# A change to a kernel

A Trainium2 kernel in Tile. Each change is traced through the code before it is run; then its result is given, and at the end why.

## The inputs

From the reference program:

~~~python
D_MODEL = 1024
BATCH = 1
SEQ = 2048
DEPTH = 1
HEAD_DIM = 64
HEADS_PER_GROUP = 8
ATTN_GROUPS = ((128, 1), (512, 4), (2048, 16))
N_GROUPS = len(ATTN_GROUPS)
N_ATTN_HEADS = N_GROUPS * HEADS_PER_GROUP
ATTN_WIDTH = HEADS_PER_GROUP * HEAD_DIM
QKV_WIDTH = N_GROUPS * 3 * ATTN_WIDTH
BLOCK = 128
POOL_WINDOWS = (2, 4, 8, 16)
POOL_GROUPS = len(POOL_WINDOWS)
POOL_WIDTH = D_MODEL // 2
PGW = POOL_WIDTH // POOL_GROUPS
NUM_BUCKETS = 32
MAX_DISTANCE = 2048
EPS = 1e-6
SPLIT_SIZES = (QKV_WIDTH, ATTN_WIDTH, POOL_WIDTH, POOL_WIDTH, D_MODEL, D_MODEL)
SPLIT_POINTS = (QKV_WIDTH,
                QKV_WIDTH + ATTN_WIDTH,
                QKV_WIDTH + ATTN_WIDTH + POOL_WIDTH,
                QKV_WIDTH + ATTN_WIDTH + 2 * POOL_WIDTH,
                QKV_WIDTH + ATTN_WIDTH + 2 * POOL_WIDTH + D_MODEL)
IN_WIDTH = QKV_WIDTH + ATTN_WIDTH + 2 * POOL_WIDTH + 2 * D_MODEL
kernel_name = "hybrid_dilated_attn_pool_gated_block"
def setup_inputs(seed: int = 0) -> dict:
    key = jax.random.key(seed)
    ks = jax.random.split(key, 14)
    f32 = jnp.float32
    nrm = lambda k, shape, s: (jax.random.normal(k, shape, f32) * s).astype(f32)
    return {
        "x": nrm(ks[0], (BATCH, SEQ, D_MODEL), 1.0),
        "c": nrm(ks[1], (BATCH, D_MODEL), 1.0),
        "norm_g": 1.0 + nrm(ks[2], (DEPTH, D_MODEL), 0.05),
        "w_ada": nrm(ks[3], (DEPTH, D_MODEL, 3 * D_MODEL), 0.5 * D_MODEL ** -0.5),
        "b_ada": nrm(ks[4], (DEPTH, 3 * D_MODEL), 0.01),
        "w_in": nrm(ks[5], (DEPTH, D_MODEL, IN_WIDTH), D_MODEL ** -0.5),
        "pool_w": nrm(ks[6], (DEPTH, POOL_GROUPS, PGW, PGW), PGW ** -0.5),
        "pool_scale": 1.0 + nrm(ks[7], (DEPTH, POOL_WIDTH), 0.1),
        "w_attn_br": nrm(ks[8], (DEPTH, ATTN_WIDTH, D_MODEL), ATTN_WIDTH ** -0.5),
        "w_pool_br": nrm(ks[9], (DEPTH, POOL_WIDTH, D_MODEL), POOL_WIDTH ** -0.5),
        "w_out": nrm(ks[10], (DEPTH, D_MODEL, D_MODEL), D_MODEL ** -0.5),
        "rel_bias": nrm(ks[11], (NUM_BUCKETS, N_ATTN_HEADS), 0.5),
        "final_g": 1.0 + nrm(ks[12], (D_MODEL,), 0.05),
    }
def setup_inputs(seed=0):
    import zlib
    import numpy as np
    out = dict(_drawn_inputs(seed))
    spreads = {}
    factors = {'norm_g': 3.259, 'b_ada': 8.0}
    for name, (base, spread) in spreads.items():
        noise = np.random.default_rng([zlib.crc32(name.encode()), seed]).standard_normal(out[name].shape)
        drawn = base * np.exp(spread * noise) if base else spread * noise
        out[name] = __import__('jax').numpy.asarray(drawn.astype(out[name].dtype))
    for name, factor in factors.items():
        out[name] = (out[name] * factor).astype(out[name].dtype)
    return out
~~~

## The kernel

This version passes the check below.

~~~python
from contextlib import ExitStack
from itertools import chain, islice
import numpy as np
import concourse.bass as bass
import concourse.tile as tile
from concourse import mybir
from concourse.masks import make_identity
from concourse._compat import with_exitstack
F32 = mybir.dt.float32
F32R = mybir.dt.float32r
AF = mybir.ActivationFunctionType
ALU = mybir.AluOpType
AX = mybir.AxisListType
PSUM = bass.MemoryType.PSUM
DRAM = bass.MemoryType.DRAM
P = 128
S = 2048
D = 1024
HALF = 1024
KC = D // P
NH = 8
EPS = 1e-6
NEG = -1e30
OFF_Z, OFF_U, OFF_ZP, OFF_GA, OFF_GP = 4608, 5120, 5632, 6144, 7168
WINS = (2, 4, 8, 16)
STEP = (1, 4, 8)
NHIST = (1, 4, 8)
GORDER = (1, 2, 0)
PAD = 16
FW = 383
RW = 132
NBIG = 34
def buckets():
    n = np.arange(S + 1)
    nf = np.maximum(n, 1).astype(np.float32)
    large = 16 + (np.log(nf / np.float32(16)) / np.float32(np.log(S / 16)) * np.float32(16)).astype(np.int32)
    return np.where(n < 16, n, np.minimum(large, 31))
def bucket_table():
    bucket = buckets()
    tab = np.zeros((33, 3, FW), np.float32)
    for g in range(3):
        for s in range(FW):
            e = 255 - s
            if 0 <= e <= (128, 128, 256)[g] and (g < 2 or e % 2 == 0):
                tab[bucket[e * STEP[g]], g, s] = 1.0
            else:
                tab[32, g, s] = NEG
    return tab
def prev_masks():
    k, q = np.arange(P)[:, None], np.arange(P)[None]
    return np.concatenate([k > q, (k + q) % 2 == 1], axis=1).astype(np.float32)
def stream():
    seq = []
    for hp in range(4):
        for g in GORDER:
            b = g * 1536 + hp * P
            seq += [("in", b + 512, "col"), ("in", b, "col"), ("in", b + 1024, "col")]
    seq += [("in", OFF_U + c * P, "col") for c in range(4)]
    seq += [("in", OFF_ZP + c * P, "col") for c in range(4)]
    for off, br in ((OFF_GP, "pbr"), (OFF_GA, "abr")):
        if br == "abr":
            seq += [("in", OFF_Z + c * P, "col") for c in range(4)]
        for u in range(4):
            seq += [("in", off + u * 256, "col"), (br, u * 256, "wide0"), ("in", off + u * 256 + P, "col")]
    seq += [("out", n * 256, k) for n in range(4) for k in ("wide0", "wide1")]
    return seq
def pack_weights(w):
    res = []
    for src, c0, kind in stream():
        a = w[src].reshape(-1, P, w[src].shape[1])
        if kind == "col":
            a = a[:, :, c0:c0 + P]
        else:
            k0 = 4 * int(kind[-1])
            a = a[k0:k0 + 4, :, c0:c0 + 256]
        res.append(a.transpose(1, 0, 2).reshape(P, 1024))
    return np.stack(res)
def tview(ap, g, t):
    if g == 0:
        return ap[:, t * P:(t + 1) * P]
    if g == 1:
        n, r = divmod(t, 4)
        return ap[:, 512 * n + r:512 * (n + 1):4]
    return ap[:, t::8]
def by_tile(ap, g):
    return ap if g == 0 else ap.rearrange("p (i r) -> p r i", r=STEP[g])
def kslot(g, t):
    if g == 1:
        n, r = divmod(t, 4)
        return r * 256 + n * P
    return t * P
def run(*gens):
    for g in gens:
        for _ in g:
            pass
def weave(main, n_main, side, n_side, skip=0):
    done = 0
    for i, _ in enumerate(main):
        while i >= skip and done < (i + 1 - skip) * n_side // (n_main - skip):
            done += 1
            next(side, None)
def mixed(main, side):
    for _ in main:
        next(side, None)
        yield
@with_exitstack
def block_kernel(ctx: ExitStack, tc: tile.TileContext, x, cols, b_gate, w_ada, wpk, pool_w, rel_bias, final_g, onehot,
                 cntw, prevs, out):
    nc = tc.nc
    const = ctx.enter_context(tc.tile_pool(name="const", bufs=1))
    big = ctx.enter_context(tc.tile_pool(name="big", bufs=NBIG))
    wp = ctx.enter_context(tc.tile_pool(name="wp", bufs=1))
    att = ctx.enter_context(tc.tile_pool(name="att", bufs=2))
    sm = ctx.enter_context(tc.tile_pool(name="sm", bufs=4))
    dram = ctx.enter_context(tc.tile_pool(name="dram", bufs=1, space=DRAM))
    ps_mm = ctx.enter_context(tc.tile_pool(name="ps_mm", bufs=2, space=PSUM))
    ps_qk = ctx.enter_context(tc.tile_pool(name="ps_qk", bufs=2, space=PSUM))
    ps_t = ctx.enter_context(tc.tile_pool(name="ps_t", bufs=1, space=PSUM))
    ps_o = ctx.enter_context(tc.tile_pool(name="ps_o", bufs=1, space=PSUM))
    et = mybir.EngineType
    start = ExitStack()
    start.enter_context(tc.manual_schedule(engines={et.PE, et.SP, et.DVE, et.Activation, et.Pool}))
    cnt = [0]
    pending_stores = []
    freed = []
    def store(dst, src, wait=4):
        pending_stores.append([wait, dst, src])
    def tick(n=1):
        for p in pending_stores:
            p[0] -= n
        freed[:] = [i - 1 for i in freed]
        while freed and freed[0] <= 0:
            freed.pop(0)
            fetch_part()
        while pending_stores and pending_stores[0][0] <= 0:
            _, dst, src = pending_stores.pop(0)
            nc.sync.dma_start(out=dst, in_=src)
    def b4(dtype=F32, name="b", n=HALF):
        cnt[0] += 1
        return big.tile([P, n], dtype, name=f"{name}{cnt[0]}", tag="b")
    def mm():
        return ps_mm.tile([P, HALF], F32, name="mm", tag="mm")
    def tp():
        return ps_t.tile([P, 512], F32, name="tp", tag="tp")
    seq = stream()
    n_blocks = len(seq)
    first_out = n_blocks - 8
    order = (list(range(n_blocks)) + list(range(first_out, n_blocks))) * 2
    raws, parts, state = {}, {}, {"raw": 0, "part": 0, "used": 0}
    def fetch_raw():
        i = state["raw"]
        if i < len(order):
            t = wp.tile([P, HALF], F32, name="wraw", tag="wraw", bufs=2)
            nc.sync.dma_start(out=t, in_=wpk[order[i]])
            raws[i] = t
            state["raw"] += 1
    def fetch_part(copy=nc.vector.tensor_copy):
        i = state["part"]
        if i >= 2 * len(order):
            return
        b, q = divmod(i, 2)
        raw = raws[b][:, q * 512:(q + 1) * 512]
        hi = wp.tile([P, 512], F32R, name="whi", tag="whi", bufs=6)
        lo = wp.tile([P, 512], F32R, name="wlo", tag="wlo", bufs=6)
        copy(out=hi, in_=raw)
        nc.gpsimd.tensor_tensor(out=lo, in0=raw, in1=hi.bitcast(F32), op=ALU.subtract)
        parts[i] = (hi, lo)
        state["part"] += 1
        if q == 1:
            del raws[b]
            fetch_raw()
    def take(kind):
        b = state["used"]
        state["used"] += 1
        assert seq[order[b]][2] == kind, (seq[order[b]], kind)
        n = P if kind == "col" else 256
        res = []
        for q in range(2):
            hi, lo = parts.pop(2 * b + q)
            res += [(hi[:, i:i + n], lo[:, i:i + n]) for i in range(0, 512, n)]
        return res
    def free():
        freed.append(2)
    def split(dst_hi, dst_lo, src, eng=nc.gpsimd):
        nc.scalar.copy(out=dst_hi, in_=src)
        eng.tensor_tensor(out=dst_lo, in0=src, in1=dst_hi.bitcast(F32), op=ALU.subtract)
    def mm3(ps, wparts, mparts, csl=slice(0, P), frees=True):
        nk = len(wparts)
        for k in range(nk):
            whi, wlo = wparts[k][0][:, csl], wparts[k][1][:, csl]
            mhi, mlo = mparts[k]
            for j, (w, m) in enumerate(((whi, mhi), (whi, mlo), (wlo, mhi))):
                for n in range(2):
                    nc.tensor.matmul(ps[:, n * 512:(n + 1) * 512], lhsT=w, rhs=m[:, n * 512:(n + 1) * 512],
                                     start=(k == 0 and j == 0), stop=(k == nk - 1 and j == 2))
            if frees and k in (nk // 2 - 1, nk - 1):
                free()
            tick()
            yield
    ident = const.tile([P, P], F32, name="ident")
    make_identity(nc, ident)
    ones = const.tile([P, P], F32, name="ones")
    nc.vector.memset(ones, 1.0)
    col = const.tile([P, 36], F32, name="col")
    nc.sync.dma_start(out=col, in_=cols)
    c_col, ng_col, bsh_col, bsc_col, psc_col = (col[:, a:b] for a, b in ((0, 8), (8, 16), (16, 24), (24, 32), (32, 36)))
    cw = const.tile([P, 4, 16], F32, name="cw")
    prevm = const.tile([P, 2, P], mybir.dt.bfloat16, name="prevm")
    mhalf = const.tile([P, 1], F32, name="mhalf")
    nc.vector.memset(mhalf, -0.5)
    def load_x(h, p, dst):
        nc.sync.dma_start(out=dst, in_=x[h * HALF + p * P:h * HALF + (p + 1) * P, :])
    def rstd(ssq, eng=nc.vector):
        ms = sm.tile([P, 1], F32, name="ms")
        eng.tensor_scalar(out=ms, in0=ssq, scalar1=1.0 / D, scalar2=EPS, op0=ALU.mult, op1=ALU.add)
        r = sm.tile([P, 1], F32, name="r")
        nc.gpsimd.tensor_tensor(out=r, in0=ms, in1=mhalf, op=ALU.pow)
        return r
    def new_x(h, p):
        xt = b4(name="x")
        load_x(h, p, xt)
        return xt
    def x_norm(xt):
        junk = att.tile([P, D], mybir.dt.bfloat16, name="junk", tag="l", bufs=3)
        ssq = sm.tile([P, 1], F32, name="ssq")
        nc.scalar.activation(out=junk, in_=xt, func=AF.Square, accum_out=ssq)
        r = rstd(ssq, nc.gpsimd)
        nc.vector.tensor_scalar(out=xt, in0=xt, scalar1=r, scalar2=None, op0=ALU.mult)
        return xt
    btab = dram.tile([3, NH, P, 256], F32, name="btab")
    fd = dram.tile([3, NH, FW], F32, name="fd")
    rb = const.tile([33, 24], F32, name="rb")
    nc.vector.memset(rb, 1.0)
    nc.sync.dma_start(out=rb[0:32, :], in_=rel_bias)
    oh = b4(name="oh")
    oh2 = b4(name="oh")
    nc.sync.dma_start(out=oh[0:33, :2 * FW], in_=onehot[:, :2 * FW])
    nc.sync.dma_start(out=oh2[0:33, :FW], in_=onehot[:, 2 * FW:])
    def offset_rows():
        for g in range(3):
            src = oh2[0:33, :FW] if g == 2 else oh[0:33, g * FW:(g + 1) * FW]
            ps = bank(g)
            nc.tensor.matmul(ps[0:NH, :FW], lhsT=rb[:, g * NH:(g + 1) * NH], rhs=src, start=True, stop=True)
            f = b4(name="fs")[:NH, :FW]
            nc.scalar.copy(out=f, in_=ps[0:NH, :FW])
            nc.sync.dma_start(out=fd[g], in_=f)
    def bias_tables():
        for g in GORDER:
            src = bass.AP(tensor=fd.tensor, offset=fd.offset + g * NH * FW + 127, ap=[[FW, NH], [-1, P], [1, 256]])
            nc.sync.dma_start(out=btab[g], in_=src)
    wav = w_ada.rearrange("(k p) n -> p k n", p=P)
    def bank(i):
        if i % 4 < 2:
            return ps_qk.tile([P, 512], F32, name="hp", tag="qk")
        return tp() if i % 4 == 2 else ps_o.tile([P, 512], F32, name="ops", tag="ops")
    def transposed_x(tiles, p0, hp_):
        n = len(tiles) * P
        for k in range(KC):
            ps = bank(k)
            for j, xt in enumerate(tiles):
                nc.tensor.transpose(ps[:, j * P:(j + 1) * P], xt[:, k * P:(k + 1) * P], ident)
            if len(hp_) == k:
                hp_.append((b4(F32R, "hhi"), b4(F32R, "hlo")))
            hi, lo = (t[:, p0 * P:p0 * P + n] for t in hp_[k])
            t = att.tile([P, 512], F32, name="hraw", tag="l", bufs=3)[:, :n]
            nc.scalar.activation(out=t, in_=ps[:, :n], func=AF.Identity, scale=gmul[:, k:k + 1],
                                 bias=shift_c[:, k:k + 1])
            nc.vector.tensor_copy(out=hi, in_=t)
            (nc.gpsimd if k % 2 else nc.vector).tensor_tensor(out=lo, in0=t, in1=hi.bitcast(F32), op=ALU.subtract)
            yield
    xT = [b4(name="xT") for _ in range(KC)]
    def raw_x(q, k):
        ps = bank(k)
        for j in range(4):
            nc.tensor.transpose(ps[:, j * P:(j + 1) * P], xs[4 * q + j][:, k * P:(k + 1) * P], ident)
        nc.scalar.copy(out=xT[k][:, q * 512:(q + 1) * 512], in_=ps)
    shift_c = const.tile([P, KC], F32, name="shift_c")
    scale_c = const.tile([P, KC], F32, name="scale_c")
    gmul = const.tile([P, KC], F32, name="gmul")
    hparts = []
    xs = [new_x(0, p) for p in range(8)]
    def ada_load(b):
        ts = []
        for q in range(4):
            t = b4(name="wada")
            for j in range(2):
                nc.sync.dma_start(out=t.rearrange("p (k j n) -> p k j n", j=2, n=256)[:, :, j, :],
                                  in_=wav[:, 2 * q:2 * q + 2, j * D + b * 256:j * D + b * 256 + 256])
            ts.append(t)
        return ts
    def ada_add(acc, t, k):
        if k == 0:
            nc.vector.tensor_scalar(out=acc, in0=t, scalar1=c_col[:, 0:1], scalar2=None, op0=ALU.mult)
        else:
            nc.vector.scalar_tensor_tensor(out=acc, in0=t, scalar=c_col[:, k:k + 1], in1=acc, op0=ALU.mult, op1=ALU.add)
    def ada_sum(ts, acc, ks):
        for k in ks:
            ada_add(acc, ts[k // 2][:, (k % 2) * 512:(k % 2) * 512 + 512], k)
    def ada_columns(b, acc):
        ps = bank(2 + b % 2)
        for i in range(4):
            nc.tensor.matmul(ps[:, i:i + 1], lhsT=acc[:, i * P:(i + 1) * P], rhs=ones[:, 0:1], start=(i == 0),
                             stop=(i == 3))
        bs = slice(2 * b, 2 * b + 2)
        nc.vector.tensor_tensor(out=scale_c[:, bs], in0=ps[:, 2:4], in1=bsc_col[:, bs], op=ALU.add)
        nc.vector.scalar_tensor_tensor(out=gmul[:, bs], in0=scale_c[:, bs], scalar=1.0, in1=ng_col[:, bs], op0=ALU.add,
                                       op1=ALU.mult)
        nc.vector.tensor_tensor(out=shift_c[:, bs], in0=ps[:, 0:2], in1=bsh_col[:, bs], op=ALU.add)
    def h_chunk(k, eng):
        t = xT[k]
        nc.scalar.activation(out=t, in_=t, func=AF.Identity, scale=gmul[:, k:k + 1], bias=shift_c[:, k:k + 1])
        hi, lo = b4(F32R, "hhi"), b4(F32R, "hlo")
        nc.scalar.copy(out=hi, in_=t)
        eng.tensor_tensor(out=lo, in0=t, in1=hi.bitcast(F32), op=ALU.subtract)
        hparts.append((hi, lo))
    def tile_constants():
        pm = b4(name="pm", n=2 * P)
        nc.sync.dma_start(out=pm, in_=prevs)
        nc.gpsimd.tensor_copy(out=prevm.rearrange("k m q -> k (m q)"), in_=pm)
    def next_h(hp_, tiles):
        for p in range(0, 8, 2):
            for i, _ in enumerate(transposed_x(tiles[p:p + 2], p, hp_)):
                if p and p < 6 and i in (3, 4):
                    x_norm(tiles[p + i - 1])
                yield
            if p < 4:
                tiles += [new_x(1, p + 4), new_x(1, p + 5)]
    kh = [[dram.tile([NHIST[g], P, 2, P], F32, name=f"kh{g}_{q}") for q in range(4)] for g in range(3)]
    vh = [[dram.tile([NHIST[g], P, P], F32, name=f"vh{g}_{q}") for q in range(4)] for g in range(3)]
    attn_d = [dram.tile([P, 4, HALF], F32, name=f"attn_d{h}") for h in range(2)]
    rows = [[dram.tile([HALF, 2, RW], F32, name=f"rows{h}_{q}") for q in range(4)] for h in range(2)]
    ucar = const.tile([P, 4, PAD], F32, name="ucar")
    gate_d = dram.tile([P, D], F32, name="gate_d")
    def first_unit(res):
        g = GORDER[0]
        blocks = [ada_load(0)]
        fetch_raw()
        fetch_raw()
        for b in range(1, 4):
            blocks.append(ada_load(b))
        accs = [b4(name="ada")[:, :512] for _ in range(4)]
        for p in range(6):
            x_norm(xs[p])
        for k in range(2):
            raw_x(0, k)
        x_norm(xs[6])
        ada_sum(blocks[0], accs[0], range(2))
        for k in range(2, 4):
            raw_x(0, k)
        x_norm(xs[7])
        for k in range(4, 8):
            raw_x(0, k)
        offset_rows()
        ada_sum(blocks[0], accs[0], range(2, 8))
        for k in range(8):
            raw_x(1, k)
        ada_columns(0, accs[0])
        for _ in range(6):
            fetch_part()
        ada_sum(blocks[1], accs[1], range(2))
        wts = [take("col") for _ in range(3)]
        kp, qp = mm(), mm()
        vp = [ps_qk.tile([P, 512], F32, name="vp", tag="qk") for _ in range(2)]
        dsts = [[kp[:, :512], kp[:, 512:]], [qp[:, :512], qp[:, 512:]], vp]
        def products(k, bs):
            hhi, hlo = hparts[k]
            for b in bs:
                whi, wlo = wts[b][k]
                for j, (w, m) in enumerate(((whi, hhi), (whi, hlo), (wlo, hhi))):
                    for n in range(2):
                        nc.tensor.matmul(dsts[b][n], lhsT=w, rhs=m[:, n * 512:(n + 1) * 512],
                                         start=(k == 0 and j == 0), stop=(k == KC - 1 and j == 2))
        for b in range(4):
            h_chunk(2 * b, nc.gpsimd if 0 < b < 3 else nc.vector)
            if b < 3:
                ada_sum(blocks[b + 1], accs[b + 1], range(4 if b else 2, 8))
            if b < 2:
                ada_sum(blocks[b + 2], accs[b + 2], range(4))
            h_chunk(2 * b + 1, nc.gpsimd if b < 3 else nc.vector)
            if 0 < b < 3:
                ada_columns(b + 1, accs[b + 1])
            products(2 * b, range(2))
            if b == 0:
                ada_columns(b + 1, accs[b + 1])
            products(2 * b, range(2, 3))
            tick()
            products(2 * b + 1, range(3))
            if b % 2:
                for _ in range(3):
                    free()
            tick()
        tick()
        bias_tables()
        nc.sync.dma_start(out=cw, in_=cntw)
        put_k(0, g, 0, kp, res)
        put_q(g, qp, res)
        vT = res["vT"] = b4(name="vT")
        for n in range(2):
            nc.scalar.copy(out=vT.rearrange("p (r n i) -> p n r i", r=4, n=2)[:, n],
                           in_=vp[n].rearrange("p (i r) -> p r i", r=4))
        load_bias(g, 0, res)
    def by_slot(t, g):
        return t if g == 0 else t.rearrange("p (r i) -> p r i", r=STEP[g])
    def put_k(h, g, hp, ps, res):
        nh = NHIST[g]
        khi, klo = b4(F32R, "khi"), b4(F32R, "klo")
        nc.scalar.copy(out=by_slot(khi, g), in_=by_tile(ps, g))
        nc.vector.tensor_tensor(out=by_slot(klo, g), in0=by_tile(ps, g), in1=by_slot(khi, g).bitcast(F32),
                                op=ALU.subtract)
        if h == 0:
            for i, t in enumerate((khi, klo)):
                if g == 1:
                    src = t.rearrange("p (r n i) -> p r n i", r=4, n=2)[:, :, 1, :]
                else:
                    src = t[:, HALF - nh * P:].rearrange("p (t i) -> p t i", i=P)
                store(kh[g][hp][:, :, i, :].rearrange("t p i -> p t i"), src.bitcast(F32))
        res["k"] = khi, klo
    def put_q(g, ps, res):
        qhi, qlo = b4(F32R, "qhi"), b4(F32R, "qlo")
        nc.scalar.activation(out=by_slot(qhi, g), in_=by_tile(ps, g), func=AF.Copy, scale=0.125)
        nc.vector.scalar_tensor_tensor(out=by_slot(qlo, g), in0=by_tile(ps, g), scalar=0.125,
                                       in1=by_slot(qhi, g).bitcast(F32), op0=ALU.mult, op1=ALU.subtract)
        res["q"] = qhi, qlo
    def load_bias(g, hp, res):
        bt = res["bias"] = att.tile([P, 2, 256], F32, name="bias", tag="bias", bufs=2)
        nc.sync.dma_start(out=bt, in_=btab[g, 2 * hp:2 * hp + 2].rearrange("h q k -> q h k"))
    def unit(h, g, hp, hparts, res):
        ps = mm()
        yield from mm3(ps, take("col"), hparts)
        put_k(h, g, hp, ps, res)
        ps = mm()
        yield from mm3(ps, take("col"), hparts)
        put_q(g, ps, res)
        load_bias(g, hp, res)
        ps = mm()
        yield from mm3(ps, take("col"), hparts)
        vT = res["vT"] = b4(name="vT")
        nc.scalar.copy(out=by_slot(vT, g), in_=by_tile(ps, g))
    def attention(h, g, hp, res):
        ks, qs = res["k"], res["q"]
        v = b4(name="v")
        vcur = [v[:, t * P:(t + 1) * P] for t in range(8)]
        bt = res["bias"]
        edge = lambda t: g == 2 or (g == 1 and t < 4) or (g == 0 and t == 0)
        st = [{} for _ in range(8)]
        if g == 0:
            attnT = b4(name="attnT")
        def prefetch(t):
            if t >= 8:
                return
            d = st[t]
            d["prev"] = None
            if h == 1 and edge(t):
                ht = {0: 0, 1: t % 4, 2: t}[g]
                d["kh"] = att.tile([P, 2, 256], F32R, name="khist", tag="khist", bufs=3)
                nc.sync.dma_start(out=d["kh"][:, :, 0:P].bitcast(F32), in_=kh[g][hp][ht])
                k0 = kslot(g, t)
                for i in range(2):
                    nc.sync.dma_start(out=d["kh"][:, i, P:256].bitcast(F32), in_=ks[i][:, k0:k0 + P].bitcast(F32))
                d["prev"] = att.tile([P, P], F32, name="vhist", tag="vhist", bufs=4)
                nc.sync.dma_start(out=d["prev"], in_=vh[g][hp][ht])
            elif not edge(t):
                d["prev"] = vcur[t - (1, 4)[g]]
        def flip(q):
            ps = tp()
            for t in range(4 * q, 4 * q + 4):
                k0 = kslot(g, t)
                nc.tensor.transpose(ps[:, (t % 4) * P:(t % 4) * P + P], res["vT"][:, k0:k0 + P], ident)
            nc.scalar.copy(out=v[:, q * 512:(q + 1) * 512], in_=ps)
            for t in range(4 * q, 4 * q + 4) if h == 0 else ():
                i = t - 8 + NHIST[g]
                if i >= 0 and g < 2:
                    store(vh[g][hp][i], vcur[t])
                elif i >= 0:
                    for j in range(2):
                        store(vh[g][hp][i][1 - j::2], vcur[t][j::2])
        def logits(t):
            d = st[t]
            if g == 0:
                d["row3"] = sm.tile([P, 3, RW], F32, name="row3", tag="row3", bufs=5)
                nc.sync.dma_start(out=d["row3"][:, 0:2, :], in_=rows[h][hp][t * P:(t + 1) * P])
                d["rw"] = d["row3"][:, 2, :]
            else:
                d["rw"] = sm.tile([P, RW], F32, name="row", tag="row", bufs=5)
            nk = d["nk"] = P if h == 0 and edge(t) else 256
            l = d["l"] = att.tile([P, 2, 256], F32, name="l", tag="l", bufs=3)
            rw = d["rw"]
            k0 = kslot(g, t)
            if nk == P:
                keys = [k[:, k0:k0 + P] for k in ks]
            elif not edge(t):
                keys = [k[:, k0 - P:k0 + P] for k in ks]
            else:
                keys = [d["kh"][:, i, :] for i in range(2)]
            qt = [q[:, k0:k0 + P] for q in qs]
            qks = [ps_qk.tile([P, 512], F32, name="qk", tag="qk") for _ in range(2)]
            for j, (qi, ki) in enumerate(((0, 0), (1, 0), (0, 1))):
                for i in range(2):
                    a = slice(64 * i, 64 * i + 64)
                    nc.tensor.matmul(qks[i][:, :nk], lhsT=qt[qi][a], rhs=keys[ki][a], start=(j == 0), stop=(j == 2))
            nm = rw[:, 128:130]
            for i in range(2):
                nc.vector.tensor_tensor_reduce(out=l[:, i, :nk], in0=qks[i][:, :nk], in1=bt[:, i, 256 - nk:],
                                               scale=-1.0, scalar=1e38, op0=ALU.add, op1=ALU.min,
                                               accum_out=nm[:, i:i + 1])
            for i in range(2):
                nc.scalar.activation(out=l[:, i, :nk], in_=l[:, i, :nk], func=AF.Exp, scale=-1.0,
                                     bias=nm[:, i:i + 1], accum_out=rw[:, 130 + i:131 + i])
            if nk == 256:
                prev, cur = l[:, :, 0:P], l[:, :, P:256]
                if g < 2:
                    d["far"] = sm.tile([P, 2], F32, name="far")
                    junk = att.tile([P, P], mybir.dt.bfloat16, name="dot", tag="dot", bufs=1)
                    nc.vector.tensor_tensor(out=cur, in0=cur, in1=prev, op=ALU.add)
                    for i in range(2):
                        nc.vector.tensor_tensor_reduce(out=junk, in0=prev[:, i, :], in1=ident, scale=1.0, scalar=0.0,
                                                       op0=ALU.mult, op1=ALU.add, accum_out=d["far"][:, i:i + 1])
                else:
                    for i in range(2):
                        nc.vector.tensor_tensor(out=cur[:, :, i::2], in0=cur[:, :, i::2], in1=prev[:, :, 1 - i::2],
                                                op=ALU.add)
        def transposed(t):
            d = st[t]
            nk = d["nk"]
            pps = tp()[:, :256].rearrange("p (i q) -> p i q", i=2)
            for i in range(2):
                nc.tensor.transpose(pps[:, i, :], d["l"][:, i, nk - P:nk], ident)
            pT = d["pT"] = att.tile([P, 2, 2, P], F32, name="pT", tag="pT", bufs=2)
            nc.scalar.copy(out=pT[:, 1], in_=pps)
            if nk == 256:
                m = prevm[:, g // 2, :].unsqueeze(1).broadcast_to([P, 2, P])
                nc.gpsimd.tensor_tensor(out=pT[:, 0], in0=pT[:, 1], in1=m, op=ALU.mult)
                nc.gpsimd.tensor_tensor(out=pT[:, 1], in0=pT[:, 1], in1=pT[:, 0], op=ALU.subtract)
                if g < 2:
                    vd = d["vd"] = att.tile([P, P], F32, name="vd", tag="vd", bufs=2)
                    nc.gpsimd.tensor_tensor(out=vd, in0=d["prev"], in1=vcur[t], op=ALU.subtract)
        def output(t):
            d = st[t]
            ops = ps_o.tile([P, 512], F32, name="ops", tag="ops")
            full = d["nk"] == 256
            vs = [(1, vcur[t])] + ([(0, d["prev"])] if full else [])
            for i in range(2):
                hs = slice(i * 64, (i + 1) * 64)
                for b, vv in vs:
                    nc.tensor.matmul(ops[:, hs], lhsT=d["pT"][:, b, i, :], rhs=vv[:, hs], start=(b == 1),
                                     stop=(b == 0 or not full))
            rw = d["rw"]
            if full and g < 2:
                for i in range(2):
                    hs = slice(i * 64, (i + 1) * 64)
                    nc.vector.scalar_tensor_tensor(out=rw[:, hs], in0=d["vd"][:, hs], scalar=d["far"][:, i:i + 1],
                                                   in1=ops[:, hs], op0=ALU.mult, op1=ALU.add)
            else:
                nc.vector.tensor_copy(out=rw[:, 0:P], in_=ops[:, :P])
            if g:
                dst = rows[h][hp][:, g - 1, :]
                if g == 1:
                    n, r = divmod(t, 4)
                    dst = dst[512 * n + r:512 * (n + 1):4, :]
                else:
                    dst = dst[t::8, :]
                store(dst, rw, 2)
                return
            row = d["row3"]
            nm, den = row[:, :, 128:130], row[:, :, 130:132]
            mn = sm.tile([P, 1, 2], F32, name="mn")
            nc.vector.tensor_reduce(out=mn.rearrange("p o h -> p (o h)"), in_=nm.rearrange("p g h -> p h g"),
                                    axis=AX.X, op=ALU.min)
            e = sm.tile([P, 3, 2], F32, name="e")
            nc.vector.tensor_tensor(out=e, in0=mn.broadcast_to([P, 3, 2]), in1=nm, op=ALU.subtract)
            nc.scalar.activation(out=e, in_=e, func=AF.Exp)
            wd = sm.tile([P, 3, 2], F32, name="wd")
            nc.vector.tensor_tensor(out=wd, in0=e, in1=den, op=ALU.mult)
            sd = sm.tile([P, 1, 2], F32, name="sd")
            nc.vector.tensor_reduce(out=sd.rearrange("p o h -> p (o h)"), in_=wd.rearrange("p g h -> p h g"),
                                    axis=AX.X, op=ALU.add)
            nc.vector.reciprocal(out=sd, in_=sd)
            nc.vector.tensor_tensor(out=e, in0=e, in1=sd.broadcast_to([P, 3, 2]), op=ALU.mult)
            ov = row[:, :, 0:P].rearrange("p g (h c) -> p g h c", c=64)
            nc.vector.tensor_tensor(out=ov, in0=ov, in1=e.unsqueeze(3).broadcast_to([P, 3, 2, 64]), op=ALU.mult)
            nc.vector.tensor_tensor(out=row[:, 0, 0:P], in0=row[:, 0, 0:P], in1=row[:, 1, 0:P], op=ALU.add)
            nc.vector.tensor_tensor(out=row[:, 0, 0:P], in0=row[:, 0, 0:P], in1=row[:, 2, 0:P], op=ALU.add)
        def joined(t):
            aps = tp() if t < 7 else ps_o.tile([P, 512], F32, name="ops", tag="ops")
            nc.tensor.transpose(aps[:, :P], st[t]["row3"][:, 0, 0:P], ident)
            nc.scalar.copy(out=attnT[:, t * P:(t + 1) * P], in_=aps[:, :P])
        prefetch(0)
        prefetch(1)
        yield
        for s in range(12):
            if s < 8:
                prefetch(s + 2)
                logits(s)
                yield
            if s < 2:
                flip(s)
                yield
            if 1 <= s < 9:
                transposed(s - 1)
                yield
            if 2 <= s < 10:
                output(s - 2)
                yield
            if g == 0 and 4 <= s:
                joined(s - 4)
                yield
        if g == 0:
            store(attn_d[h][:, hp, :], attnT)
    def sigmoid(ps):
        s = b4(name="sg")
        nc.scalar.activation(out=s, in_=ps, func=AF.Sigmoid)
        return s
    def msplit(m, eng=nc.gpsimd):
        hi, lo = b4(F32R, "mhi"), b4(F32R, "mlo")
        nc.scalar.copy(out=hi, in_=m)
        eng.tensor_tensor(out=lo, in0=m, in1=hi.bitcast(F32), op=ALU.subtract)
        return [(hi[:, j * 512:(j + 1) * 512], lo[:, j * 512:(j + 1) * 512]) for j in range(2)]
    def branch(hparts, gated, merged, mparts=None):
        add = bool(merged)
        if not add:
            merged += [[], []]
        for u in range(4):
            if not add:
                for q in range(2):
                    merged[q].append(b4(name="mg"))
            for j in range(2):
                ps = mm()
                yield from mm3(ps, take("col"), hparts)
                sg = sigmoid(ps)
                if j == 0:
                    wb = take("wide0")
                elif u == 3 and add:
                    for i in range(3):
                        mparts += msplit(merged[0][i])
                ps = mm()
                yield from mm3(ps, wb, gated, slice(j * P, (j + 1) * P), frees=(j == 1))
                msl = slice(j * 512, j * 512 + 512)
                for q in range(2):
                    psl = slice(q * 512, q * 512 + 512)
                    if not add:
                        nc.vector.tensor_tensor(out=merged[q][u][:, msl], in0=ps[:, psl], in1=sg[:, psl], op=ALU.mult)
                    else:
                        nc.vector.tensor_tensor(out=sg[:, psl], in0=ps[:, psl], in1=sg[:, psl], op=ALU.mult)
                        m = merged[q][u][:, msl]
                        (nc.vector if u == 3 else nc.gpsimd).tensor_tensor(out=m, in0=m, in1=sg[:, psl], op=ALU.add)
        if add:
            mparts += msplit(merged[0][3])
    def pool_in(h, hparts, pooled, todo):
        for gi in range(4):
            ps = mm()
            for _ in mm3(ps, take("col"), hparts):
                next(todo[0], None) if todo else None
                yield
            cur = b4(name="u0")
            nc.scalar.copy(out=cur, in_=ps)
            todo[:] = [chain(*todo, pool_sums(h, gi, cur, pooled))]
    def pool_sums(h, gi, u0, pooled):
        pad = ucar[:, gi, :]
        if h == 0:
            pad = sm.tile([P, PAD], F32, name="pad", tag="pad")
            nc.vector.memset(pad, 0.0)
            nc.vector.tensor_copy(out=ucar[:, gi, :], in_=u0[:, HALF - PAD:])
        cur = u0
        d = 1
        while d < WINS[gi]:
            nxt = b4(name="us")
            nc.vector.tensor_tensor(out=nxt[:, d:], in0=cur[:, d:], in1=cur[:, :HALF - d], op=ALU.add)
            nc.vector.tensor_tensor(out=nxt[:, :d], in0=cur[:, :d], in1=pad[:, PAD - d:], op=ALU.add)
            if 2 * d < WINS[gi]:
                npad = sm.tile([P, PAD], F32, name="pad", tag="pad")
                nc.vector.tensor_tensor(out=npad[:, 2 * d - 1:], in0=pad[:, 2 * d - 1:], in1=pad[:, d - 1:PAD - d],
                                        op=ALU.add)
                pad = npad
            cur = nxt
            d *= 2
            yield
        if h == 0:
            nc.vector.tensor_tensor(out=cur[:, :PAD], in0=cur[:, :PAD], in1=cw[:, gi, :], op=ALU.mult)
        nc.vector.scalar_tensor_tensor(out=cur, in0=cur, scalar=1.0 / WINS[gi], in1=u0, op0=ALU.mult, op1=ALU.subtract)
        yield
        phi, plo = b4(F32R, "phi"), b4(F32R, "plo")
        split(phi, plo, cur)
        pooled.append((phi, plo))
        yield
    def pool_weights():
        pw = b4(name="pw", n=512)
        nc.sync.dma_start(out=pw.rearrange("c (g e) -> c g e", e=P), in_=pool_w.rearrange("g c e -> c g e"))
        pwh = b4(F32R, "pwh", 512)
        pwl = b4(F32R, "pwl", 512)
        split(pwh, pwl, pw)
        return pwh, pwl
    def pool_out(hparts, pooled, gated, pwh, pwl, todo):
        for gi in range(4):
            ps = mm()
            for _ in mm3(ps, take("col"), hparts):
                next(todo[0], None)
                yield
            assert len(pooled) > gi
            sg = sigmoid(ps)
            nc.vector.tensor_tensor(out=sg, in0=ps, in1=sg, op=ALU.mult)
            phi, plo = pooled[gi]
            gsl = slice(gi * P, (gi + 1) * P)
            for q in range(2):
                sl = slice(q * 512, (q + 1) * 512)
                ps = bank(q)
                for i, (w, m) in enumerate(((pwh, phi), (pwh, plo), (pwl, phi))):
                    nc.tensor.matmul(ps, lhsT=w[:, gsl], rhs=m[:, sl], start=(i == 0), stop=(i == 2))
                nc.vector.scalar_tensor_tensor(out=sg[:, sl], in0=ps, scalar=psc_col[:, gi:gi + 1], in1=sg[:, sl],
                                               op0=ALU.mult, op1=ALU.mult)
            ghi, glo = b4(F32R, "gphi"), b4(F32R, "gplo")
            split(ghi, glo, sg)
            gated.append((ghi, glo))
    def attn_gate(h, hparts, gated):
        for c in range(4):
            ps = mm()
            yield from mm3(ps, take("col"), hparts)
            sg = sigmoid(ps)
            nc.vector.tensor_tensor(out=sg, in0=ps, in1=sg, op=ALU.mult)
            at = b4(name="at")
            nc.sync.dma_start(out=at, in_=attn_d[h][:, c, :])
            nc.gpsimd.tensor_tensor(out=at, in0=at, in1=sg, op=ALU.mult)
            ghi, glo = b4(F32R, "gahi"), b4(F32R, "galo")
            split(ghi, glo, at)
            gated.append((ghi, glo))
    def gate_rows():
        bg = b4(name="bg")
        nc.sync.dma_start(out=bg, in_=b_gate.partition_broadcast(P))
        acc = b4(name="ada")
        ts = []
        for k in range(KC + 2):
            if k < KC:
                ts.append(b4(name="wada"))
                nc.sync.dma_start(out=ts[k], in_=wav[:, k, 2 * D:])
            if k >= 2:
                ada_add(acc, ts[k - 2], k - 2)
            yield
        for _ in range(4):
            yield
        for n in range(2):
            sl = slice(n * 512, (n + 1) * 512)
            ps = tp()
            nc.tensor.matmul(ps, lhsT=ones, rhs=acc[:, sl], start=True, stop=True)
            nc.vector.tensor_tensor(out=bg[:, sl], in0=ps, in1=bg[:, sl], op=ALU.add)
            yield
        nc.sync.dma_start(out=gate_d, in_=bg)
    def out_half(h, q, mparts, rows_bc):
        gate_bc, fg_bc = rows_bc
        lag = 2 - h * q
        ys, ssqs = [], []
        for p in range(4):
            y = b4(name="y")
            load_x(h, 4 * q + p, y)
            ys.append(y)
            ssqs.append(sm.tile([P, 4], F32, name="ssq4"))
        def finish(n, p, t):
            y = ys[p][:, n * 256:(n + 1) * 256]
            (nc.gpsimd if n < 2 else nc.vector).tensor_tensor(out=y, in0=y, in1=t, op=ALU.add)
            nc.scalar.activation(out=t, in_=y, func=AF.Square, accum_out=ssqs[p][:, n:n + 1])
        def normed(p):
            y = ys[p]
            ssq = sm.tile([P, 1], F32, name="ssq")
            nc.vector.tensor_reduce(out=ssq, in_=ssqs[p], axis=AX.X, op=ALU.add)
            r = rstd(ssq, nc.gpsimd)
            yo = b4(name="yo")
            nc.vector.tensor_tensor(out=yo, in0=y, in1=fg_bc, op=ALU.mult)
            nc.scalar.activation(out=yo, in_=yo, func=AF.Copy, scale=r)
            t0 = h * HALF + (4 * q + p) * P
            store(out[t0:t0 + P, :], yo, 2)
        for n in range(4):
            wo = take("wide0") + take("wide1")
            pst = mm()
            def product(k, p, fresh, last, pos):
                mhi, mlo = (t[:, p * P:(p + 1) * P] for t in mparts[k])
                for i, (st, mv) in enumerate(((mhi, wo[k][0]), (mhi, wo[k][1]), (mlo, wo[k][0]))):
                    nc.tensor.matmul(pst[:, pos:pos + 256], lhsT=st, rhs=mv, start=(fresh and i == 0),
                                     stop=(last and i == 2))
            if n < 3:
                for k in range(KC):
                    for p in range(4):
                        product(k, p, k == 0 and p % 2 == 0, k == KC - 1 and p % 2 == 1, p * 256)
                    if k % 2:
                        free()
                    tick()
                    yield
                t = b4(name="yt").rearrange("p (t c) -> p t c", c=256)
                gn = gate_bc[:, n * 256:(n + 1) * 256].unsqueeze(1).broadcast_to([P, 4, 256])
                nc.vector.tensor_tensor(out=t, in0=pst.rearrange("p (t c) -> p t c", c=256), in1=gn, op=ALU.mult)
                for p in range(4):
                    finish(n, p, t[:, p, :])
            else:
                for p in range(4):
                    if p:
                        pst = mm()
                    for k in range(KC):
                        product(k, p, k == 0, k == KC - 1, 0)
                        if p == 3 and k % 2:
                            free()
                        if k % 4 == 3:
                            tick()
                            yield
                    t = att.tile([P, 256], F32, name="yt", tag="pT", bufs=2)
                    nc.vector.tensor_tensor(out=t, in0=pst[:, :256], in1=gate_bc[:, n * 256:],
                                            op=ALU.mult)
                    finish(n, p, t)
                    if p >= lag:
                        normed(p - lag)
                for p in range(4 - lag, 4):
                    normed(p)
    for h in range(2):
        queue, n_queue = iter(()), 0
        gates = gate_rows() if h == 0 else iter(())
        for hp in range(4):
            for g in GORDER:
                res = {}
                if not (h or hp) and g == GORDER[0]:
                    first_unit(res)
                    start.close()
                    ctx.enter_context(tc.manual_schedule(engines={et.PE, et.SP}))
                    tile_constants()
                else:
                    main = unit(h, g, hp, hparts, res)
                    weave(mixed(main, gates) if hp or g == GORDER[-1] else main, 24, queue, n_queue, 1)
                    run(queue)
                queue = attention(h, g, hp, res)
                n_queue = 28 if g else 36
        pooled, merged, gated = [], [], []
        pwh, pwl = pool_weights()
        todo = []
        weave(pool_in(h, hparts, pooled, todo), 32, queue, n_queue)
        run(queue)
        run(pool_out(hparts, pooled, gated, pwh, pwl, todo))
        run(branch(hparts, gated, merged))
        gated = []
        run(attn_gate(h, hparts, gated))
        m0 = []
        run(branch(hparts, gated, merged, m0))
        rows_bc = b4(name="gate"), b4(name="fg")
        nc.sync.dma_start(out=rows_bc[0], in_=gate_d)
        nc.sync.dma_start(out=rows_bc[1], in_=final_g.partition_broadcast(P))
        mparts = []
        xs1, hparts = [], [] if h == 0 else hparts
        def ahead():
            for i in range(4):
                if h == 0:
                    xs1.append(new_x(1, i))
                yield
            for i in range(4):
                mparts.extend(msplit(merged[1][i], nc.vector))
                yield
                if h == 0:
                    x_norm(xs1[i])
                yield
        side = ahead()
        weave(out_half(h, 0, m0, rows_bc), 32, side, 12, 2)
        run(side)
        if h == 0:
            side = next_h(hparts, xs1)
            weave(out_half(h, 1, mparts, rows_bc), 32, side, 32, 1)
            run(side)
        else:
            run(out_half(h, 1, mparts, rows_bc))
    tick(100)
_OUT_SHAPE = (S, D)
def kernel(**inputs):
    import concourse.bacc as _bacc
    import concourse.tile as _tile
    from concourse import mybir as _mybir
    from concourse.bass_utils import run_bass_kernel_spmd as _run
    v = {k: np.asarray(a) for k, a in inputs.items()}
    chunks = lambda a: a.reshape(-1, P).T
    b_ada = v["b_ada"][0]
    cols = np.concatenate([chunks(v["c"][0]), chunks(v["norm_g"][0]), chunks(b_ada[:D]), chunks(b_ada[D:2 * D]),
                           chunks(v["pool_scale"][0])], axis=1)
    cntw = np.stack([np.float32(w) / np.minimum(np.arange(1, PAD + 1), w).astype(np.float32) for w in WINS])
    wpk = pack_weights({"in": v["w_in"][0], "abr": v["w_attn_br"][0], "pbr": v["w_pool_br"][0], "out": v["w_out"][0]})
    arrs = {
        "x": v["x"][0], "cols": cols, "b_gate": b_ada[2 * D:], "w_ada": v["w_ada"][0], "wpk": wpk,
        "pool_w": v["pool_w"][0], "rel_bias": v["rel_bias"], "final_g": v["final_g"],
        "onehot": bucket_table().reshape(33, 3 * FW),
        "cntw": np.ascontiguousarray(np.broadcast_to(cntw, (P, 4, PAD))),
        "prevs": prev_masks(),
    }
    nc = _bacc.Bacc("TRN2", target_bir_lowering=False, num_devices=1)
    arrays, args = {}, []
    for name, a in arrs.items():
        a = np.ascontiguousarray(a)
        arrays[f"in_{name}_dram"] = a
        args.append(nc.dram_tensor(f"in_{name}_dram", a.shape, _mybir.dt.from_np(a.dtype), kind="ExternalInput").ap())
    args.append(nc.dram_tensor("out_0_dram", _OUT_SHAPE, F32, kind="ExternalOutput").ap())
    with _tile.TileContext(nc) as tc:
        block_kernel(tc, *args)
    r = _run(nc, [arrays], core_ids=[0])
    return r.results[0]["out_0_dram"].reshape(1, S, D)
~~~

## The check

Each version is built for the chip and then run in the instruction-level simulator with its race detector on. The run must end, and the outputs must be finite and agree with the reference within bounds. A version can fail by a data race, a semaphore race, a deadlock, NaN or inf, wrong values, a read of memory that it has not written, or a refusal by the build. The simulator fills memory that was never written with NaN and refuses most reads of bytes that still belong to an earlier tile. Tile gives a tile its slot at its first write; tiles of one tag take their slots in the order in which the code first writes them, while other ready work may be reordered; a deadlock over slots is found when the kernel is built.

## Change 1, to the kernel above

~~~diff
--- before.py
+++ after.py
@@ -150,12 +150,13 @@
     def fetch_raw():
         i = state["raw"]
         if i < len(order):
-            t = wp.tile([P, HALF], F32, name="wraw", tag="wraw", bufs=2)
+            t = b4(name="wraw") if i == 2 else wp.tile([P, HALF], F32, name="wraw", tag="wraw", bufs=2)
             nc.sync.dma_start(out=t, in_=wpk[order[i]])
             raws[i] = t
             state["raw"] += 1
-    def fetch_part(copy=nc.vector.tensor_copy):
-        i = state["part"]
+    def fetch_part(i=None, copy=nc.vector.tensor_copy):
+        if i is None:
+            i = state["part"]
         if i >= 2 * len(order):
             return
         b, q = divmod(i, 2)
@@ -165,20 +166,20 @@
         copy(out=hi, in_=raw)
         nc.gpsimd.tensor_tensor(out=lo, in0=raw, in1=hi.bitcast(F32), op=ALU.subtract)
         parts[i] = (hi, lo)
-        state["part"] += 1
+        state["part"] = max(state["part"], i + 1)
         if q == 1:
             del raws[b]
+        if q == 1 and b != 2:
             fetch_raw()
     def take(kind):
         b = state["used"]
         state["used"] += 1
         assert seq[order[b]][2] == kind, (seq[order[b]], kind)
         n = P if kind == "col" else 256
-        res = []
-        for q in range(2):
-            hi, lo = parts.pop(2 * b + q)
-            res += [(hi[:, i:i + n], lo[:, i:i + n]) for i in range(0, 512, n)]
-        return res
+        return halves(2 * b, n) + halves(2 * b + 1, n)
+    def halves(i, n):
+        hi, lo = parts.pop(i)
+        return [(hi[:, j:j + n], lo[:, j:j + n]) for j in range(0, 512, n)]
     def free():
         freed.append(2)
     def split(dst_hi, dst_lo, src, eng=nc.gpsimd):
@@ -241,11 +242,11 @@
             src = oh2[0:33, :FW] if g == 2 else oh[0:33, g * FW:(g + 1) * FW]
             ps = bank(g)
             nc.tensor.matmul(ps[0:NH, :FW], lhsT=rb[:, g * NH:(g + 1) * NH], rhs=src, start=True, stop=True)
-            f = b4(name="fs")[:NH, :FW]
+            f = att.tile([P, 512], F32, name="fs", tag="l", bufs=3)[:NH, :FW]
             nc.scalar.copy(out=f, in_=ps[0:NH, :FW])
             nc.sync.dma_start(out=fd[g], in_=f)
-    def bias_tables():
-        for g in GORDER:
+    def bias_tables(gs):
+        for g in gs:
             src = bass.AP(tensor=fd.tensor, offset=fd.offset + g * NH * FW + 127, ap=[[FW, NH], [-1, P], [1, 256]])
             nc.sync.dma_start(out=btab[g], in_=src)
     wav = w_ada.rearrange("(k p) n -> p k n", p=P)
@@ -301,6 +302,8 @@
         for i in range(4):
             nc.tensor.matmul(ps[:, i:i + 1], lhsT=acc[:, i * P:(i + 1) * P], rhs=ones[:, 0:1], start=(i == 0),
                              stop=(i == 3))
+        return ps
+    def ada_scale(b, ps):
         bs = slice(2 * b, 2 * b + 2)
         nc.vector.tensor_tensor(out=scale_c[:, bs], in0=ps[:, 2:4], in1=bsc_col[:, bs], op=ALU.add)
         nc.vector.scalar_tensor_tensor(out=gmul[:, bs], in0=scale_c[:, bs], scalar=1.0, in1=ng_col[:, bs], op0=ALU.add,
@@ -333,12 +336,12 @@
     gate_d = dram.tile([P, D], F32, name="gate_d")
     def first_unit(res):
         g = GORDER[0]
+        accs = [t[:, i * 512:(i + 1) * 512] for t in (b4(name="ada"), b4(name="ada")) for i in range(2)]
         blocks = [ada_load(0)]
-        fetch_raw()
-        fetch_raw()
+        for _ in range(3):
+            fetch_raw()
         for b in range(1, 4):
             blocks.append(ada_load(b))
-        accs = [b4(name="ada")[:, :512] for _ in range(4)]
         for p in range(6):
             x_norm(xs[p])
         for k in range(2):
@@ -354,35 +357,38 @@
         ada_sum(blocks[0], accs[0], range(2, 8))
         for k in range(8):
             raw_x(1, k)
-        ada_columns(0, accs[0])
-        for _ in range(6):
-            fetch_part()
-        ada_sum(blocks[1], accs[1], range(2))
-        wts = [take("col") for _ in range(3)]
+        ps = ada_columns(0, accs[0])
+        for i in (0, 2, 4):
+            fetch_part(i)
+        ada_scale(0, ps)
+        bias_tables(GORDER[:1])
+        load_bias(g, 0, res)
+        wts = [halves(i, P) for i in (0, 2, 4)]
+        state["used"] += 3
         kp, qp = mm(), mm()
         vp = [ps_qk.tile([P, 512], F32, name="vp", tag="qk") for _ in range(2)]
         dsts = [[kp[:, :512], kp[:, 512:]], [qp[:, :512], qp[:, 512:]], vp]
-        def products(k, bs):
+        def products(k, js):
             hhi, hlo = hparts[k]
-            for b in bs:
-                whi, wlo = wts[b][k]
-                for j, (w, m) in enumerate(((whi, hhi), (whi, hlo), (wlo, hhi))):
+            for j in js:
+                for b in range(3):
+                    w, m = (wts[b][k][j == 1], hlo if j == 2 else hhi)
                     for n in range(2):
                         nc.tensor.matmul(dsts[b][n], lhsT=w, rhs=m[:, n * 512:(n + 1) * 512],
                                          start=(k == 0 and j == 0), stop=(k == KC - 1 and j == 2))
         for b in range(4):
-            h_chunk(2 * b, nc.gpsimd if 0 < b < 3 else nc.vector)
+            h_chunk(2 * b, nc.vector if b == 0 else nc.gpsimd)
+            if b == 0:
+                for i in (1, 3, 5):
+                    fetch_part(i, nc.scalar.copy)
+                for w, q in zip(wts, (1, 3, 5)):
+                    w += halves(q, P)
+            h_chunk(2 * b + 1, nc.gpsimd if b < 3 else nc.vector)
             if b < 3:
-                ada_sum(blocks[b + 1], accs[b + 1], range(4 if b else 2, 8))
-            if b < 2:
-                ada_sum(blocks[b + 2], accs[b + 2], range(4))
-            h_chunk(2 * b + 1, nc.gpsimd if b < 3 else nc.vector)
-            if 0 < b < 3:
-                ada_columns(b + 1, accs[b + 1])
-            products(2 * b, range(2))
-            if b == 0:
-                ada_columns(b + 1, accs[b + 1])
-            products(2 * b, range(2, 3))
+                ada_sum(blocks[b + 1], accs[b + 1], range(8))
+            products(2 * b, range(3))
+            if b < 3:
+                ada_scale(b + 1, ada_columns(b + 1, accs[b + 1]))
             tick()
             products(2 * b + 1, range(3))
             if b % 2:
@@ -390,7 +396,7 @@
                     free()
             tick()
         tick()
-        bias_tables()
+        bias_tables(GORDER[1:])
         nc.sync.dma_start(out=cw, in_=cntw)
         put_k(0, g, 0, kp, res)
         put_q(g, qp, res)
@@ -398,7 +404,6 @@
         for n in range(2):
             nc.scalar.copy(out=vT.rearrange("p (r n i) -> p n r i", r=4, n=2)[:, n],
                            in_=vp[n].rearrange("p (i r) -> p r i", r=4))
-        load_bias(g, 0, res)
     def by_slot(t, g):
         return t if g == 0 else t.rearrange("p (r i) -> p r i", r=STEP[g])
     def put_k(h, g, hp, ps, res):
~~~

### Trace

1. Hunks in diff order.
 - `fetch_raw`: raw block 2 goes into a `b4` tile (tag `b`, 34 slots) instead of tag `wraw` (2 slots).
 - `fetch_part`: takes an explicit index and a copy function; `state["part"]` becomes a maximum; block 2 no longer triggers `fetch_raw`.
 - `take`/`halves`: the popping of one part is factored out.
 - `offset_rows`: `fs` moves from tag `b` to tag `l` (3 slots).
 - `bias_tables(gs)`: takes a list of groups.
 - `ada_columns` is split into itself and `ada_scale`.
 - `first_unit`: `accs` becomes halves of two tiles; three raw fetches come first; parts 0, 2, 4 are fetched before 1, 3, 5; bias group 1 is built and loaded early; products run j outside b; the ada sums are regrouped.

2. Raw and part bookkeeping. Three up-front calls fetch raws 0, 1, 2; only `i == 2` uses `b4`. Parts 0, 2, 4 read `raws[0..2][:, 0:512]`, leaving `state["part"]` at 1, 3, 5. Parts 1, 3, 5 take the second halves and give max(5,2)=5, 5, 6. Part 1 deletes raw 0 and fetches raw 3; part 3 fetches raw 4; part 5 fetches nothing because of `if q == 1 and b != 2`. Raws 3 and 4 are then held and the next part is 6, as in the old sequence. Could a `fetch_part()` without an index run while `state["part"]` is 5? It would come only from `tick` with `freed` non-empty, and the first `free()` is at `b % 2`, so b=1. Parts 1, 3, 5 are taken at b=0.

3. Weight lists. `halves(i, P)` gives 4 pairs; `wts` has three lists of k=0..3, and `w += halves(q, P)` extends each list in place to k=4..7. `products(0)` and `products(1)` at b=0 need only k=0,1, and the extension precedes them anyway. `state["used"] += 3` makes the next `take` use block 3, parts 6 and 7. The names and indices agree.

4. Slots of `whi`/`wlo` (6 each). First writes are 0, 2, 4, 1, 3, 5. At b=1 three frees are set to 2 after `products(3)`; the tick there makes them 1, the first tick at b=2 makes them 0, and parts 6, 7, 8 are written. They need the slots of 0, 2, 4, whose last readers are in `products(3)`, already issued. At b=3 the frees come after `products(7)`, the last reader of 1, 3, 5; the ticks there and after the loop give parts 9, 10, 11. The raws are present: raw 3 for 6, 7; raw 4 for 8, 9; raw 5, fetched after part 7, for 10, 11. No part waits on a reader issued behind it.

5. Tag `b`, the tightest count. First writes: `oh`, `oh2`, 8 `x` = 10; block 0's 4 `wada` = 14; `wraw` 2 = 15; 12 more `wada` = 27; `xT` 0, 1 = 29; the first `ada` tile = 30; then `xT` 2..7 = 36. `blocks[0][0]` is released after `ada_sum(blocks[0], accs[0], range(2))`, so `xT[6]` fits at 34 live and `xT[7]` needs one more slot. Does that lock up? `xT[7]` is first written by ScalarE in `raw_x(0, 7)`. In the code's order the next releases are `xs[0]` to `xs[3]`, through the transposes of `raw_x(0, 7)` on PE, which stand before that copy; `blocks[0][1]` to `[3]` come later, through the DVE work `ada_sum(blocks[0], accs[0], range(2, 8))`. That work needs the loaded `wada`, `c_col`, an `acc` that already has its slot, and on DVE's list only `x_norm(xs[7])` before it. The Square of `x_norm(xs[7])` stands on ScalarE ahead of `raw_x(0, 4)`, and its `rstd` is on Pool. Nothing there depends on `xT[7]`, and no other first write of tag `b` lies between. The order is kept per engine and per tag, so DVE proceeds and slots appear. A wait for these slots is not a cycle.

6. Tag `b` afterwards. With block 0 (4), `oh`, `oh2` and all `x` gone, the holders are 12 `wada`, `wraw`, 8 `xT`, one `ada` = 22. Each `h_chunk` adds two and frees one `xT`; `wraw` goes after part 5; blocks 1..3 free four each. The peak is well under 34, and the end holds 16 `h` tiles plus `khi`, `klo`, `qhi`, `qlo`, `vT`.

7. `fs` in tag `l`. A slot is 2048 bytes per partition: junk is 1024 bf16, `l` is 512 fp32, `fs` is 512 fp32. The tag does not grow. Three `fs` reuse slots of the last three junk tiles, whose Squares precede them on ScalarE; their release is the DMA to `fd[g]`, before any attention tile. Only `[:NH, :FW]` is written and only that is read.

8. Early bias. `bias_tables(GORDER[:1])` reads `fd` for g=1: offset 127 with steps -1 and 1 covers row elements 0..382, inside FW=383. `fd[1]` is written by `nc.sync.dma_start(out=fd[g], in_=f)` in `offset_rows`, which is called earlier. The Trainium skill's DMA page says one queue does not order two DMAs, so a completion wait is needed. Both accesses carry the tile's `fd.tensor`, and Tile derives the wait from overlapping accesses; the same holds for `btab[1]` and `load_bias`. On SP these waits stand ahead of raws 3 and 4, but `fs` depends on neither. Groups 2 and 0 are built before their units load them. `res["bias"]` takes one of two `bias` slots and is read by the first attention.

9. Shared `ada` tiles. `accs[0]` and `accs[1]` are columns 0..511 and 512..1023 of one tile. Every k=0 call overwrites its half through `tensor_scalar`, so no unwritten byte is read. Block b+1 now gets `range(8)` once, in place of the removed split ranges, for b=0..2; every k occurs once.

10. Scale order. `h_chunk(0)` and `(1)` read `gmul[:, 0:2]` from `ada_scale(0, ps)`, issued before the loop. `h_chunk(2b+2)` reads what `ada_scale(b + 1, ...)` wrote in the previous trip; b=3 reads columns 6, 7 from b=2. `ps` alternates between `tp` and `ops`, one bank each, read before the next use.

11. Products. j=0 is whi·hhi; j=1 picks index `True`, wlo·hhi; j=2 is whi·hlo: the same three terms. Six destinations: two banks in each of `kp` and `qp`, one in each `vp`. 4+2+1+1 = 8 banks. Each destination's `start` occurs once, at k=0, j=0, and is its first matmul; the PSUM page says a first matmul clears its whole bank, and no two groups share a bank. `stop` is at k=7, j=2.

12. Engine cross-waits at b=0. ScalarE: chunk 0, copies of parts 1, 3, 5, chunk 1. Pool: lows 0, 2, 4, then 1, 3, 5, then chunk 1's low. DVE: copies 0, 2, 4, scale 0, chunk 0's low, sum 1, scale 1. PE: products 0, columns 1, products 1. Products 0 need DVE's chunk 0 low and Pool's first lows; scale 1 needs columns 1. No backward edge appears. ScalarE writing F32R from fp32 in SBUF is legal as an fp32-type copy, and Pool touches only SBUF.

13. Weighing. The arithmetic terms are unchanged and no access lacks a writer. The riskiest new access is the extra `b` tile, with which `xT[7]` needs one more slot; it is closed by the transposes of `raw_x(0, 7)`, which release `xs[0]` to `xs[3]` without needing it. Forecast: the version should pass, with a slot deadlock as the leftover risk.

Verdict before the run: it passes the check (chance of passing: 84 in 100).

### Result

The version passed the check. It also gave the right result on a Trainium2 chip.

## Why change 1 passed

A near version deadlocked:

~~~text
DeadlockException: Deadlock detected!
Tile pad_6664 (needed by I-6665, InstTensorTensor from kernel.py::675) is waiting for a slot of tag 'pad' (without tag= or offset=, a tile's tag is its name) of pool 'sm' (bufs=4); all of that tag's slots are held by pad_6248, pad_6453, pad_6459, pad_6658.
Tile wraw_1192 (needed by I-1193, InstDMACopy from kernel.py::154) is waiting for a slot of tag 'wraw' (without tag= or offset=, a tile's tag is its name) of pool 'wp' (bufs=2); all of that tag's slots are held by wraw_1035, wraw_874.
[cut]
~~~

From that version to this one:

~~~diff
--- before.py
+++ after.py
@@ -170,4 +170,5 @@
         if q == 1:
             del raws[b]
+        if q == 1 and b != 2:
             fetch_raw()
     def take(kind):
@@ -336,4 +337,5 @@
     def first_unit(res):
         g = GORDER[0]
+        accs = [t[:, i * 512:(i + 1) * 512] for t in (b4(name="ada"), b4(name="ada")) for i in range(2)]
         blocks = [ada_load(0)]
         for _ in range(3):
@@ -341,5 +343,4 @@
         for b in range(1, 4):
             blocks.append(ada_load(b))
-        accs = [b4(name="ada")[:, :512] for _ in range(4)]
         for p in range(6):
             x_norm(xs[p])
~~~

The fragile place is the count of raw weight blocks on tag `wraw`, which has `bufs=2`. Raw block 2 now lives in a `b4` tile, so it takes no `wraw` slot and finishing it returns none. Parts 1 and 3 finish raws 0 and 1 and fetch raws 3 and 4 into those two slots. Part 5 finishes raw 2, and `if q == 1 and b != 2:` stops a fetch there. From then on each new raw replaces a finished one.

The near version lacks that guard. It also allots `accs` as four separate tiles of tag `b`, but the printed part of the message names no tile of that tag. Part 5 also fetches raw 5, so SP's list always holds a raw load whose slot comes free only with a later part. The message shows it: `wraw_1192` waits while `wraw_1035` and `wraw_874` hold both slots. SP and PE keep the code's order under `manual_schedule`, so later SP loads stand behind that wait. The rest of the cycle is likely this: the part that would free a slot needs matmuls queued behind work that needs one of those loads. The printed message does not name those links; the `pad` wait is likely a consequence.

In the kernel before the change, two up-front `fetch_raw` calls and one per finished raw matched the two slots. The rule comes from the code and the message: fetches in flight must not exceed their tag's slots when the release lies later in the order and needs work queued behind the waiting fetch.

The trace in hindsight. Step 2 decided it: it ran parts 1, 3 and 5 and found raws 3 and 4 held, with no fetch after part 5. Step 4 carried that on to raw 5 after part 7. Recounted, step 5's 36 first writes, step 8's row range 0..382 and step 11's 8 banks agree with the code. The pass settles the leftover doubt of a slot deadlock. Step 2 did not say what an extra fetch would do; the near run shows it.

To carry over. When one block of a prefetch ring is moved to another pool, check that finishing that block no longer triggers a fetch into the ring, and count the fetches issued against the ring's slots.
